# A change to a kernel

A Trainium2 kernel in raw Bass. Each change is traced through the code before it is run; then its result is given, and at the end why.

## The inputs

From the reference program:

~~~python
D_MODEL = 2048
BATCH = 1
SEQ = 256
DEPTH = 1
PLE_DIM = 256
A_HEADS = 16
A_KV_GROUPS = 4
A_REP = A_HEADS // A_KV_GROUPS
HEAD_DIM = 64
A_WIDTH = A_HEADS * HEAD_DIM
A_KV_WIDTH = A_KV_GROUPS * HEAD_DIM
CMP_LEN = 32
CMP_STRIDE = 16
CMP_RATIO = CMP_LEN // CMP_STRIDE
SEL_BLOCK = 64
SEL_TOP_N = 16
WINDOW = 512
Q_BLOCK = 128
FORCE_BONUS = 1000.0
B_WIDTH = D_MODEL // 2
B_GROUPS = 8
B_GROUP_DIM = B_WIDTH // B_GROUPS
B_CHUNK = 128
N_BRANCHES = 2
NEG = -1e30
EPS = 1e-6
IN_SPLITS = [A_WIDTH,
             6 * A_KV_WIDTH,
             3 * A_HEADS,
             A_WIDTH,
             2 * B_WIDTH,
             B_WIDTH,
             N_BRANCHES * D_MODEL]
IN_WIDTH = int(sum(IN_SPLITS))
SPLIT_IDX = [int(c) for c in np.cumsum(IN_SPLITS)[:-1]]
DEPTH_2 = 2
N_META = 16
GRID_W = 64
EPS_2 = 1e-5
N_EVEN = (DEPTH_2 + 1) // 2
N_ODD = DEPTH_2 // 2
SSD_HEAD_DIM = 64
SSD_WIDTH = D_MODEL
SSD_HEADS = SSD_WIDTH // SSD_HEAD_DIM
SSD_GROUPS = 8
SSD_STATE = 128
def setup_inputs(seed=0):
    out = dict(first_inputs(seed))
    for name, value in second_inputs(seed + 1).items():
        if name != "x":
            out[name + "_2"] = value
    return out
def setup_inputs(seed=0):
    import zlib
    import numpy as np
    out = dict(_drawn_inputs(seed))
    spreads = {}
    factors = {'cmp_pe_k': 8.0,
     'cmp_w1_k': 3.673,
     'cmp_w2_k': 3.627,
     'cmp_pe_v': 5.703,
     'ln_v_g': 7.526,
     'ln_v_b': 8.0,
     'sgu_b': 4.974,
     'e_norm_g_2': 3.155,
     'e_conv_b_2': 3.18,
     'e_ssd_norm_g_2': 4.87,
     'e_dw_b_2': 7.323,
     'e_ln_g_2': 8.0,
     'e_ln_b_2': 8.0,
     'o_norm_g_2': 8.0,
     'o_rpb_2': 8.0,
     'final_norm_g_2': 22.166,
     'e_D_2': 37.911}
    for name, (base, spread) in spreads.items():
        noise = np.random.default_rng([zlib.crc32(name.encode()), seed]).standard_normal(out[name].shape)
        drawn = base * np.exp(spread * noise) if base else spread * noise
        out[name] = __import__('jax').numpy.asarray(drawn.astype(out[name].dtype))
    for name, factor in factors.items():
        out[name] = (out[name] * factor).astype(out[name].dtype)
    return out
~~~

## The kernel

This version passes the check below. Parts that the changes do not touch are left out, as marked.

~~~python
from contextlib import ExitStack
import concourse.bass as bass
from concourse import mybir
F = mybir.dt.float32
R = mybir.dt.float32r
ALU = mybir.AluOpType
ACT = mybir.ActivationFunctionType
AX = mybir.AxisListType
ds = bass.ds
P = 128
D = 2048
DT = D // P
# ... lines 13 to 70 left out
_SPLITS = [("h1", 4), ("p", 1), ("oa1", 4), ("ob1", 4), ("merged", 4), ("x1", 4), ("h2", 4), ("h2s", 4), ("ya", 4),
           ("yb", 4), ("h3", 4), ("o3", 4)]
SPL = {}
# ... lines 74 to 91 left out
class Steps:
    def __init__(self, eng, sem):
        self.eng, self.sem, self.n = eng, sem, 0
    def do(self, ins):
        ins.then_inc(self.sem, 1)
        self.n += 1
    def sync(self, back=0):
        self.eng.wait_ge(self.sem, self.n - back)
def build(nc, A, out):
    with ExitStack() as ctx:
# ... lines 102 to 111 left out
        MH = sb("op_hi", [P, DT, T2], R)
        ML = sb("op_lo", [P, DT, T2], R)
# ... lines 114 to 128 left out
        ps = ctx.enter_context(nc.psum_tensor("ps", [P, 8, 512], F))
        def ar(off, *dims):
# ... lines 131 to 133 left out
            assert off + n <= AN, (off, dims)
            v = arena[:, off:off + n]
# ... lines 136 to 196 left out
        PH, PL = MH[:, 6:8, 0:S1], ML[:, 6:8, 0:S1]
# ... lines 198 to 239 left out
        def both(b, step, lo, n, o=slice(0, P)):
# ... lines 241 to 272 left out
        wide = [r[:, :].rearrange("p (t n) -> p t n", t=8) for r in raw]
        hi8 = [r[:, :].rearrange("p (t n) -> p t n", t=8) for r in whi]
        lo8 = [r[:, :].rearrange("p (t n) -> p t n", t=8) for r in wlo]
        landed = [S(f"chunk_landed_{i}") for i in range(RING)]
        hi_ready, half_done = S("hi_ready"), S("half_done")
        lo_sem = {"dve": S("lo_dve"), "pool": S("lo_pool")}
        acc_free = S("acc_free")
        src_ready, mh_ready, ml_ready = S("src_ready"), S("mh_ready"), S("ml_ready")
        def half_view(buf, c, n):
            name = STREAM_OF[c]
            if name in NARROW:
                w = 8 * NARROW[name]
                return buf[:, n * w:(n + 1) * w]
            if name == "ple":
                return buf[:, :].rearrange("p (t n) -> p t n", t=2)[:, :, 512 * n:512 * n + 512]
            return buf[:, :].rearrange("p (t n) -> p t n", t=8)[:, :, P * n:P * n + P]
        def lo_wait(eng, c, n):
            who, count = LO[2 * c + n]
            eng.wait_ge(lo_sem[who], count)
        def raw_free(eng, c):
            for who in ("dve", "pool"):
                counts = [LO[2 * c + n][1] for n in range(2) if LO[2 * c + n][0] == who]
                if counts:
                    eng.wait_ge(lo_sem[who], max(counts))
        def load_chunk(sp_eng, s, i, dst, src):
            c = s.c0 + i
            if c >= RING:
                raw_free(sp_eng, c - RING)
            sp_eng.dma_start(dst, src).then_inc(landed[c % RING], 16)
        def load_stream(sp_eng, name, between=None):
            s = ST[name]
            w, col, row = SRC[name]
            per = s.chunks // s.pairs
            for i in range(s.chunks):
                r = row + 8 * (i % per)
                at = col + 256 * (i // per)
                load_chunk(sp_eng, s, i, wide[(s.c0 + i) % RING], w[:, r:r + 8, at:at + 256])
                if between is not None:
                    between(i)
        def split_hi(act, c, n):
            if c >= CHUNKS:
                return
            if n == 0:
                act.wait_ge(landed[c % RING], 16 * (c // RING + 1))
            if c >= 2:
                same = KIND[c] == KIND[c - 2]
                act.wait_ge(half_done, 2 * c + n - 3 if same else 2 * c - 2)
            nc.scalar.activation(half_view(whi[c % 2], c, n), half_view(raw[c % RING], c, n), ACT.Copy).then_inc(hi_ready, 1)
        def split_lo(eng, kind, c, n):
            if c >= CHUNKS or LO[2 * c + n][0] != kind:
                return
            own = nc.vector if kind == "dve" else nc.gpsimd
            eng.wait_ge(hi_ready, 2 * c + n + 1)
            own.tensor_tensor(half_view(wlo[c % 2], c, n), half_view(raw[c % RING], c, n), half_view(whi[c % 2], c, n).bitcast(F),
                              ALU.subtract).then_inc(lo_sem[kind], 1)
        def halves(eng, kind, c):
            for n in range(2):
                if kind == "act":
                    split_hi(eng, c, n)
                else:
                    split_lo(eng, kind, c, n)
        def pair_wait(eng, s, j):
            eng.wait_ge(half_done, 2 * (s.c0 + (j + 1) * s.chunks // s.pairs))
        def stream_side(eng, kind, name, evac=None, extra=None, pre=None):
            s = ST[name]
            per = s.chunks // s.pairs
            for i in range(s.chunks):
                if pre is not None:
                    pre(i)
                halves(eng, kind, s.c0 + i + 2)
                if (i + 1) % per == 0 and evac is not None:
                    j = i // per
                    pair_wait(eng, s, j)
                    evac(j, (s.p0 + j) % 2)
                if extra is not None:
                    extra(i)
        def multiply(pe, s, i, n, NT, off=0, tile0=0, need=None):
            cpp = s.chunks // s.pairs
            c = s.c0 + i
            j = i // cpp
# ... lines 353 to 376 stand in the diff
            for i in range(lo, s.chunks if hi is None else hi):
                for n in range(2):
                    multiply(pe, s, i, n, NT, off, tile0, need)
        def narrow(pe, name, n, NT):
            s = ST[name]
            c = s.c0
            pe.wait_ge(acc_free, s.p0 - 1)
            for h in range(2):
                lo_wait(pe, c, h)
            wh = whi[c % 2][:, 0:DT * n].rearrange("p (t n) -> p t n", t=DT)
            wl = wlo[c % 2][:, 0:DT * n].rearrange("p (t n) -> p t n", t=DT)
            o = ps[0:n, 2 * (s.p0 % 2), 0:NT]
            for t in range(DT):
                xh, xl = MH[:, t, 0:NT], ML[:, t, 0:NT]
                nc.tensor.matmul(o, wh[:, t, :], xh, start=(t == 0), stop=False)
                nc.tensor.matmul(o, wh[:, t, :], xl, start=False, stop=False)
                mm = nc.tensor.matmul(o, wl[:, t, :], xh, start=False, stop=(t == DT - 1))
            mm.then_inc(half_done, 2)
        def pairof(par):
            return slice(2 * par, 2 * par + 2)
        def split_op_act(act, name, src, hi, per, free_at=0, only=None):
            g0, n = SPL[name]
            if free_at:
                act.wait_ge(half_done, 2 * free_at)
            for g in range(n) if only is None else [only]:
                act.wait_ge(src_ready, g0 + g + 1)
                nc.scalar.activation(hi(g), src(g), ACT.Copy).then_inc(mh_ready, 1)
        def split_op_dve(dve, name, src, hi, lo, g):
            g0, n = SPL[name]
            dve.wait_ge(mh_ready, g0 + g + 1)
            nc.vector.tensor_tensor(lo(g), src(g), hi(g).bitcast(F), ALU.subtract).then_inc(ml_ready, 1)
        def h1_psum(g):
            return ps[:, 2 * g:2 * g + 2, :].rearrange("p b (a n) -> p (b a) n", a=2)
        def op(t, NT, n=4, tile0=0, off=0):
            return lambda g: t[:, tile0 + n * g:tile0 + n * (g + 1), off:off + NT]
        norm_sq, norm_ms, norm_rt = S("norm_sq"), S("norm_ms"), S("norm_rt")
        NORM = {n: i for i, n in enumerate(["cf"])}
        sq_done, sq_used, sq_total = S("sq_done"), S("sq_used"), S("sq_total")
        def hi_scaled(act, name, src, row, g, free_at):
            g0, _ = SPL[name]
            act.wait_ge(half_done, 2 * free_at)
            act.wait_ge(src_ready, g0 + g + 1)
            for t in range(4 * g, 4 * g + 4):
                x = src(t)
                ins = nc.scalar.activation(MH[:, t, 0:x.shape[-1]], x, ACT.Copy, scale=PC[:, t, row:row + 1])
            ins.then_inc(mh_ready, 1)
        def lo_scaled(dve, name, src, row, g):
            g0, _ = SPL[name]
            dve.wait_ge(mh_ready, g0 + g + 1)
            for t in range(4 * g, 4 * g + 4):
                x = src(t)
                NT = x.shape[-1]
                ins = nc.vector.scalar_tensor_tensor(out=ML[:, t, 0:NT], in0=x, scalar=PC[:, t, row:row + 1],
                                                     in1=MH[:, t, 0:NT].bitcast(F), op0=ALU.mult, op1=ALU.subtract)
            ins.then_inc(ml_ready, 1)
        def square_pair(act, e, j, src):
            if j >= 3:
                act.wait_ge(sq_used, 7 * e + j - 2)
            nc.scalar.activation(SQZ[:, 0 if j == 0 else 1 + j % 2, :, 0:src.shape[-1]], src, ACT.Square).then_inc(sq_done, 1)
        def sum_pair(dve, e, j, NT):
            dve.wait_ge(sq_done, 8 * e + j + 1)
            if j >= 2:
                dve.wait_ge(sq_used, 7 * e + j - 1)
            nc.vector.tensor_tensor(SQZ[:, 0, :, 0:NT], SQZ[:, 0, :, 0:NT], SQZ[:, 1 + j % 2, :, 0:NT], ALU.add).then_inc(sq_used, 1)
        def total_pe(pe, e, bank, NT):
            pe.wait_ge(sq_used, 7 * e + 7)
            for k in range(2):
                mm = nc.tensor.matmul(ps[:, bank, 0:NT], ones[:, :], SQZ[:, 0, k, 0:NT], start=(k == 0), stop=(k == 1))
            mm.then_inc(sq_total, 1)
        block = ctx.enter_context(nc.Block())
        @block.sync
        def _(sp_eng):
            nc.sync.dma_start(NGR, bass.AP(A["norm_g"].tensor, 0, [[0, 1], [S1, 8], [1, S1]])).then_inc(S("norm_g_landed"), 16)
            for tt in range(2):
                nc.sync.dma_start(xnat[:, tt], A["x"][0, P * tt:P * tt + P, :]).then_inc(S(f"x_landed_{tt}"), 16)
            for n in ("kvc", "qa", "qb", "kvs"):
                load_stream(sp_eng, n)
            s = ST["gate"]
            load_chunk(sp_eng, s, 0, raw[s.c0 % RING][:, 0:DT * 48].rearrange("p (t n) -> p t n", t=DT),
                       W_in[:, :, C_GATE:C_ZA])
# ... lines 457 to 520 left out
        def _(pool):
# ... lines 522 to 616 left out
            pool.wait_ge(ml_ready, sum(SPL["merged"]))
# ... lines 618 to 648 left out
            pool.wait_ge(ml_ready, sum(SPL["h3"]))
# ... lines 650 to 677 left out
        def _(act):
# ... lines 679 to 707 left out
            for g_ in range(4):
                act.wait_ge(S("h1_psum"), g_ + 1)
                nc.scalar.activation(op(MH, S1)(g_), h1_psum(g_), ACT.Copy).then_inc(mh_ready, 1)
# ... lines 711 to 763 left out
            for m in range(mg.chunks):
                if m == 31:
                    split_op_act(act, "p", lambda gg: pT, lambda gg: PH, 1, mg.end - 1)
                    for j in range(3):
                        split_op_act(act, "oa1", op(ZA, S1, 2), op(MH, S1, 2), 4, mg.end - 1, only=j)
# ... lines 769 to 804 left out
            for i in range(2):
# ... lines 806 to 811 left out
                if i == 1:
                    split_op_act(act, "oa1", op(ZA, S1, 2), op(MH, S1, 2), 4, s.end, only=3)
                halves(act, "act", s.c0 + i + 2)
            def ob1_hi(i):
                if i < 4:
                    split_op_act(act, "ob1", op(ZB, S1, 2), op(MH, S1, 2, 8), 4, ST["ple"].end, only=i)
            side("upa", extra=ob1_hi)
            def merged_early(i):
                if i in (2, 4):
                    split_op_act(act, "merged", op(GA, S1), op(MH, S1), 4, ST["upa"].end, only=i // 2 - 1)
            side("upb", extra=merged_early)
            for gq in range(2, 4):
                split_op_act(act, "merged", op(GA, S1), op(MH, S1), 4, ST["upb"].end, only=gq)
            def x1_early(i):
                if i == 15:
                    for gq in range(2):
                        split_op_act(act, "x1", op(RES, S1, off=META), op(MH, S1), 4, ST["out1"].end - 1, only=gq)
            side("out1", pre=x1_early)
            for gq in range(2, 4):
                split_op_act(act, "x1", op(RES, S1, off=META), op(MH, S1), 4, ST["out1"].end, only=gq)
# ... lines 832 to 843 left out
            def h2_hi(gq, free_at):
                g0, _ = SPL["h2"]
                act.wait_ge(half_done, 2 * free_at)
                act.wait_ge(S("gains_ready"), 1)
                act.wait_ge(src_ready, g0 + gq + 1)
                nc.scalar.activation(MH[:, 4 * gq:4 * gq + 4, 0:META], MEG[:, 4 * gq:4 * gq + 4], ACT.Copy)
                for t in range(4 * gq, 4 * gq + 4):
                    ins = nc.scalar.activation(MH[:, t, META:T2], RES[:, t, META:T2], ACT.Copy, scale=FEG[:, t:t + 1])
                ins.then_inc(mh_ready, 1)
# ... lines 853 to 889 left out
            def h2s_early(i):
                if i == 15:
                    for gq in range(2):
                        split_op_act(act, "h2s", op(H2S, T2), op(MH, T2), 4, ST["gg"].end - 1, only=gq)
# ... lines 894 to 899 left out
            for gq in range(2, 4):
                split_op_act(act, "h2s", op(H2S, T2), op(MH, T2), 4, ST["gg"].end, only=gq)
# ... lines 902 to 1015 left out
            def yb_early(i):
                if i == 15:
                    for gq in range(2):
                        split_op_act(act, "yb", op(GU, T2), op(MH, T2), 4, ST["oa"].end - 1, only=gq)
            side("oa", extra=cf_steps, pre=yb_early)
            for gq in range(2, 4):
                split_op_act(act, "yb", op(GU, T2), op(MH, T2), 4, ST["oa"].end, only=gq)
# ... lines 1023 to 1084 left out
            for i in range(SH + 6, SH + 16):
                if i == SH + 15:
                    for gq in range(2):
                        split_op_act(act, "o3", op(QO, S1), op(MH, S1), 4, z3.end - 1, only=gq)
# ... lines 1089 to 1093 left out
            for gq in range(2, 4):
                split_op_act(act, "o3", op(QO, S1), op(MH, S1), 4, z3.end, only=gq)
# ... lines 1096 to 1113 left out
        def _(dve):
# ... lines 1115 to 1134 left out
            def h1_lo(g_):
                dve.wait_ge(mh_ready, g_ + 1)
                V.tensor_tensor(op(ML, S1)(g_), h1_psum(g_), op(MH, S1)(g_).bitcast(F), ALU.subtract).then_inc(ml_ready, 1)
# ... lines 1138 to 1271 left out
            for m in range(mg.chunks):
                if m == 31:
                    split_op_dve(dve, "p", lambda gg: pT, lambda gg: PH, lambda gg: PL, 0)
                    for gq in range(3):
                        split_op_dve(dve, "oa1", op(ZA, S1, 2), op(MH, S1, 2), op(ML, S1, 2), gq)
# ... lines 1277 to 1348 left out
            def merged_lo(gq):
                split_op_dve(dve, "merged", op(GA, S1), op(MH, S1), op(ML, S1), gq)
            one("ple")
            split_op_dve(dve, "oa1", op(ZA, S1, 2), op(MH, S1, 2), op(ML, S1, 2), 3)
            halves(dve, "dve", ST["ple"].end + 1)
            dve.wait_ge(S("ga_sig"), 1)
            def ob1_lo(i):
                if 1 <= i < 5:
                    split_op_dve(dve, "ob1", op(ZB, S1, 2), op(MH, S1, 2, 8), op(ML, S1, 2, 8), i - 1)
# ... lines 1358 to 1361 left out
            def add_res(NT, off=0, name=None):
                def evac(j, par):
                    r = RES[:, tl(j), off:off + NT]
# ... lines 1365 to 1371 left out
            def x1_lo(gq):
                split_op_dve(dve, "x1", op(RES, S1, off=META), op(MH, S1), op(ML, S1), gq)
# ... lines 1374 to 1394 left out
            def h2_lo(gq):
                g0, _ = SPL["h2"]
                dve.wait_ge(mh_ready, g0 + gq + 1)
                V.tensor_tensor(ML[:, 4 * gq:4 * gq + 4, 0:META], MEG[:, 4 * gq:4 * gq + 4], MH[:, 4 * gq:4 * gq + 4, 0:META].bitcast(F), ALU.subtract)
                for t in range(4 * gq, 4 * gq + 4):
                    ins = V.scalar_tensor_tensor(out=ML[:, t, META:T2], in0=RES[:, t, META:T2], scalar=FEG[:, t:t + 1],
                                                 in1=MH[:, t, META:T2].bitcast(F), op0=ALU.mult, op1=ALU.subtract)
                ins.then_inc(ml_ready, 1)
# ... lines 1403 to 1454 left out
            def times(dst, name, NT, per=2, base=0):
# ... lines 1456 to 1545 left out
            def h2s_lo(gq):
                split_op_dve(dve, "h2s", op(H2S, T2), op(MH, T2), op(ML, T2), gq)
# ... lines 1548 to 1757 left out
            def yb_early(i):
                if i == 15:
                    for gq in range(2):
                        split_op_dve(dve, "yb", op(GU, T2), op(MH, T2), op(ML, T2), gq)
            side("oa", oa_add, extra=cf_steps, pre=yb_early)
            for gq in range(2, 4):
                split_op_dve(dve, "yb", op(GU, T2), op(MH, T2), op(ML, T2), gq)
# ... lines 1765 to 1789 left out
            def scaled(dst, j, p, off, NT, by=1.0):
                V.scalar_tensor_tensor(out=dst[:, tl(j), 0:NT], in0=ps[:, pairof(p % 2), 0:NT], scalar=by,
                                       in1=rstd[:, off:off + NT].unsqueeze(1).to_broadcast([P, 2, NT]),
# ... lines 1793 to 1865 left out
            for i in range(SH + 6, SH + 16):
# ... lines 1867 to 1871 left out
                if i == SH + 14:
                    for gq in range(2):
                        split_op_dve(dve, "o3", op(QO, S1), op(MH, S1), op(ML, S1), gq)
            for k in (6, 7):
                gate_o(k)
            for gq in range(2, 4):
                split_op_dve(dve, "o3", op(QO, S1), op(MH, S1), op(ML, S1), gq)
# ... lines 1879 to 1917 left out
        def _(pe):
# ... lines 1919 to 1954 left out
            for i in range(4):
                stream_pe(pe, "kvc", need="h1", lo=i, hi=i + 1)
# ... lines 1957 to 2104 left out
            pe.wait_ge(ml_ready, sum(SPL["p"]))
            for i in range(2):
                c = s.c0 + i
                wh = whi[c % 2][:, :].rearrange("p (t n) -> p t n", t=2)
                wl = wlo[c % 2][:, :].rearrange("p (t n) -> p t n", t=2)
                for j in range(4):
# ... lines 2111 to 2114 left out
                    for n in range(2):
                        o = ps[:, 2 * ((s.p0 + pr) % 2) + n, 0:S1]
                        cc = slice((2 * j + n) * P, (2 * j + n + 1) * P)
                        for k in range(2):
                            T.matmul(o, wh[:, k, cc], PH[:, k, :], start=(k == 0), stop=False)
                            T.matmul(o, wh[:, k, cc], PL[:, k, :], start=False, stop=False)
                            mm = T.matmul(o, wl[:, k, cc], PH[:, k, :], start=False, stop=(k == 1))
                    mm.then_inc(half_done if j % 2 == 1 else S("ple_even_psum"), 1)
            stream_pe(pe, "upa", need="oa1")
            stream_pe(pe, "upb", tile0=8, need="ob1")
            stream_pe(pe, "out1", need="merged")
            stream_pe(pe, "pgate", need="x1", hi=3)
# ... lines 2127 to 2129 left out
            stream_pe(pe, "gv", NT=T2, need="h2", hi=2)
# ... lines 2131 to 2134 left out
            stream_pe(pe, "gv", NT=T2, need="h2", lo=2)
# ... lines 2136 to 2150 left out
            stream_pe(pe, "xs", NT=T2, need="h2s")
# ... lines 2152 to 2206 left out
            for i in range(ST["oa"].chunks):
                stream_pe(pe, "oa", NT=T2, need="ya", lo=i, hi=i + 1)
# ... lines 2209 to 2218 left out
            stream_pe(pe, "ob", NT=T2, need="yb")
# ... lines 2220 to 2229 left out
            for i in range(ST["v"].chunks):
                stream_pe(pe, "v", NT=T2, need="h3", lo=i, hi=i + 1)
# ... lines 2232 to 2265 left out
            def odd_half(i, n):
                if i >= kq.chunks:
                    multiply(pe, z3, i - kq.chunks, n, S1, off=META)
                elif i % 4 < 2:
                    multiply(pe, kq, i, n, T2)
                else:
                    multiply(pe, kq, i, n, S1, off=META)
# ... lines 2273 to 2296 left out
            for i in range(ST["o3"].chunks):
                stream_pe(pe, "o3", NT=S1, need="o3", lo=i, hi=i + 1)
# ... lines 2299 to 2320 left out
~~~

## The check

Each version is built for the chip and then run in the instruction-level simulator with its race detector on. The run must end, and the outputs must be finite and agree with the reference within bounds. A version can fail by a data race, a semaphore race, a deadlock, NaN or inf, wrong values, a read of memory that it has not written, or a refusal by the build. The simulator fills memory that was never written with NaN and refuses most reads of bytes that still belong to an earlier tile. The race detector takes semaphore waits and drains, with what follows from them, as order. Queue order serves between TensorE's matmuls and transposes, except in the row-tile case below; on another engine it does not order a compute instruction's write after an earlier compute instruction's read, whatever the distance. It also counts as data races, when nothing orders them, two engines on one PSUM bank and 32-partition quadrant, reads included; two matmuls from different row tiles of one tiling mode into one bank and quadrant; and two Pool instructions in which different Q7 cores both read or both write the same 16 partitions, the cores being counted from each operand's start partition. A wait on an engine's compute instruction covers its earlier compute instructions. Most reads of SBUF or PSUM bytes last written under another tensor's name are refused, padding included.

## Change 1, to the kernel above

~~~diff
--- before.py
+++ after.py
@@ -353,24 +353,27 @@
             b = 2 * ((s.p0 + j) % 2)
             if n == 0 and i % cpp == 0 and s.p0 + j >= 2:
                 pe.wait_ge(acc_free, s.p0 + j - 1)
-            pe.wait_ge(hi_ready, 2 * c + n + 1)
-            for k in range(8):
-                t = tile0 + 8 * (i % cpp) + k
+            o = ps[:, b + n, 0:NT]
+            def group_wait(sem, t):
                 if need is not None and n == 0 and j == 0:
                     g0, groups = SPL[need]
                     per = 8 * cpp // groups
                     if (t - tile0) % per == 0:
-                        pe.wait_ge(ml_ready, g0 + (t - tile0) // per + 1)
-                wh = hi8[c % 2][:, k, n * P:(n + 1) * P]
-                xh, xl = MH[:, t, off:off + NT], ML[:, t, off:off + NT]
-                o = ps[:, b + n, 0:NT]
-                nc.tensor.matmul(o, wh, xh, start=(i % cpp == 0 and k == 0), stop=False)
-                nc.tensor.matmul(o, wh, xl, start=False, stop=False)
+                        pe.wait_ge(sem, g0 + (t - tile0) // per + 1)
+            pe.wait_ge(hi_ready, 2 * c + n + 1)
+            for k in range(8):
+                t = tile0 + 8 * (i % cpp) + k
+                group_wait(mh_ready, t)
+                nc.tensor.matmul(o, hi8[c % 2][:, k, n * P:(n + 1) * P], MH[:, t, off:off + NT], start=(i % cpp == 0 and k == 0), stop=False)
+            for k in range(8):
+                t = tile0 + 8 * (i % cpp) + k
+                group_wait(ml_ready, t)
+                nc.tensor.matmul(o, hi8[c % 2][:, k, n * P:(n + 1) * P], ML[:, t, off:off + NT], start=False, stop=False)
             lo_wait(pe, c, n)
             for k in range(8):
                 t = tile0 + 8 * (i % cpp) + k
-                wl = lo8[c % 2][:, k, n * P:(n + 1) * P]
-                mm = nc.tensor.matmul(o, wl, MH[:, t, off:off + NT], start=False, stop=(i % cpp == cpp - 1 and k == 7))
+                mm = nc.tensor.matmul(o, lo8[c % 2][:, k, n * P:(n + 1) * P], MH[:, t, off:off + NT],
+                                      start=False, stop=(i % cpp == cpp - 1 and k == 7))
             mm.then_inc(half_done, 1)
         def stream_pe(pe, name, NT=S1, off=0, tile0=0, need=None, lo=0, hi=None):
             s = ST[name]
~~~

### Trace

**Step 1. The diff, in order.** There is one hunk, inside `multiply`.
- `o = ps[:, b + n, 0:NT]` is hoisted above the loops; the bank is the same.
- `group_wait(sem, t)` keeps the condition `need is not None and n == 0 and j == 0` and the count `g0 + (t - tile0) // per + 1`, with the semaphore now a parameter.
- The single loop (hi·hi, then hi·lo, per tile) becomes two loops. The first runs 8 matmuls over `MH` behind `mh_ready`, and the second runs 8 over `ML` behind `ml_ready`.
- The third loop (`lo8` by `MH`) only inlines `wl`. `lo_wait` and `half_done` stay.

No shape, dtype or buffer is new. The touched objects are `ps`, `MH`, `ML`, `hi8`, `lo8`, `mh_ready` and `ml_ready`.

**Step 2. Accumulation order and flags.** Is the start flag still on the first matmul of the group? In chunk i=0, k=0 of loop one has `start=(i % cpp == 0 and k == 0)`, and it is the first matmul issued to bank `b + n`. All others have `start=False`, and `stop` stays on the last k of the third loop at `i % cpp == cpp - 1`. With cpp = 2, chunk 1 of a pair starts nothing and adds. The same 24 products per half are summed in another fp32 order, which is a rounding-size change. `mm` is the last matmul of the third loop, and matmuls complete in program order, so `half_done` still covers the whole half. This closes.

**Step 3. Does `mh_ready` carry the same numbering as `ml_ready`?** `split_op_act` increments `mh_ready` once per group. `split_op_dve` waits `mh_ready >= g0 + g + 1` and then increments `ml_ready` once. `h1_lo` waits `g_ + 1`; `h2_lo` and `lo_scaled` use `g0 + ... + 1`. So the count that `group_wait(mh_ready, t)` uses is the one the lo side already relies on. `MH` for group g is written before that increment: in `h2_hi` and `hi_scaled` it sits on the last activation of the group, and a wait on an engine's compute instruction covers its earlier compute instructions. The operand reads close for `MH`, and `ML` keeps its own wait.

**Step 4. The waits by hand, for need="h1".** `("h1", 4)` is first in `_SPLITS`, so g0 = 0, groups = 4, and with cpp = 2, per = 4. For i=0, n=0:
- `hi_ready >= 1`, which the ACT weight split satisfies;
- loop one: t=0 waits `mh_ready >= 1`, t=4 waits `mh_ready >= 2`;
- loop two: t=0 waits `ml_ready >= 1`, t=4 waits `ml_ready >= 2`.

For i=1, n=0 the counts are 3 and 4. At n=1 and j=1 nothing is waited, and the queue already passed the larger counts. No wait points backwards, so a deadlock is not suggested: DVE needs only `mh_ready` for its part, and ACT needs only `S("h1_psum")`.

**Step 5. What else did the old `ml_ready` wait order?** Formerly the first matmul of the stream came after `ml_ready >= 1`, so the lo split of group 0 had finished before PE wrote anything. The question is whether that split reads something PE writes.

For h1 the source is PSUM:
`return ps[:, 2 * g:2 * g + 2, :].rearrange("p b (a n) -> p (b a) n", a=2)`.
Group 0 lives in banks 0 and 1, group 1 in 2 and 3, group 2 in 4 and 5, group 3 in 6 and 7. ACT reads it in `nc.scalar.activation(op(MH, S1)(g_), h1_psum(g_), ACT.Copy).then_inc(mh_ready, 1)`. DVE reads it again in
`dve.wait_ge(mh_ready, g_ + 1)` / `V.tensor_tensor(op(ML, S1)(g_), h1_psum(g_), op(MH, S1)(g_).bitcast(F), ALU.subtract).then_inc(ml_ready, 1)`.

The matmul target is `b = 2 * ((s.p0 + j) % 2)`. `kvc` is the first stream loaded, and its pair 0 goes to banks 0 and 1 if `s.p0` is 0. The `ST` table is left out. With an odd p0 the target would be banks 2 and 3, group 1's source, which the old first wait of `ml_ready >= 1` would not have protected; the passing version therefore points to an even p0. Under either parity the target still holds an h1 group that DVE reads.

**Step 6. Following the first trip after the change.** ACT finishes group 0 and `mh_ready` becomes 1. That one value releases two instructions:
- DVE: `h1_lo(0)` reads banks 0 and 1, all 128 partitions.
- PE: loop one, k=0 writes `ps[:, 0, 0:NT]` with start=True, after `mh_ready >= 1`.

PE waits `ml_ready >= 1` only in loop two, after loop one has issued up to eight matmuls into bank 0. Does another wait order them? `acc_free` is skipped, because `s.p0 + j >= 2` is false at p0 = 0, j = 0. `hi_ready >= 1` comes from ACT, and `split_hi` for c = 0 waits only on `landed`, nothing of DVE. The loop `stream_pe(pe, "kvc", need="h1", lo=i, hi=i + 1)` adds no wait in its printed lines. PE lines 1919 to 1954 are left out; nothing printed there orders PE after `h1_lo(0)`.

So a PE write and a DVE read of one bank, in every quadrant, are unordered. The Trainium skill's page on PSUM says that two engines on one bank and 32-partition quadrant at once raise a collision, and the check counts that as a data race. The bytes overlap too: columns 0:256 of bank 0 hold the first tile of h1, so the lo part could be taken from an overwritten source.

**Step 7. Do other streams share this?** For p, oa1, ob1, merged, x1, h2s, yb and o3 the printed sources are SBUF tiles (`ZA`, `ZB`, `GA`, `RES`, `H2S`, `GU`, `QO`), not the accumulator banks, and their PSUM pairs are gated by `acc_free`. The h1 chunks 2 and 3 write banks 2 and 3 only after chunk 1 waited `ml_ready >= 4`, so that pair is safe. Bank 1 (n=1) is written after loop two of n=0 waited `ml_ready >= 2`. The exposure is bank 0 in chunk 0.

**Step 8. Weighing.** Flags, counts, operand readiness and progress all close. The removed order is the one between DVE's second read of the h1 banks and PE's first accumulation into them: `mh_ready` releases both. Wrong ML values are a possible consequence, depending on timing, but the missing order exists on every schedule, so the race detector should report it first. The forecast is a data race on PSUM bank 0 between the first `kvc` matmul and `h1_lo(0)`.

Verdict before the run: it fails with a data race (chance of passing: 4 in 100).

### Result

The version failed with a data race.

~~~text
PsumBankConflict: PSUM bank conflict (core 0): PE WRITE(ps) and the earlier DVE READ(ps) both use PSUM bank 0, partitions 0-31, and nothing orders them: the earlier instruction is DVE instruction #14 and engine PE is only synchronized with DVE instructions through #13.
Prior Instruction I-4573 : DVE TensorTensor wait:S[mh_ready]>=1 out=[dt.float32r@op_lo_set:[[4352, 128], [272, 4], [1, 256]]] in=[dt.float32@ps_set:[[4096, 128], [1, 1024]], dt.float32@op_hi_set:[[4352, 128], [272, 4], [1, 256]]] op=AluOpType.subtract  update:S[ml_ready]++1
Current Instruction I-9453 :  PE Matmult wait:S[mh_ready]>=1 out=[dt.float32@ps_set:[[4096, 128], [1, 256]]] in=[dt.float32r@op_hi_set:[[4352, 128], [1, 256]], dt.float32r@whi0_set:[[2048, 128], [1, 128]]] start_tensor_calc=True stop_tensor_calc=False tile_size=(128, 128) tile_position=(0, 0) 
~~~

## Trying a fix

Step 6 found it. Current I-9453 is the first `kvc` matmul, writing bank 0 after `mh_ready >= 1`. Prior I-4573, DVE instruction #14, is `h1_lo(0)`, still reading `h1_psum(0)`. PE must wait for its `ml_ready` increment before that write.

~~~diff
--- before.py
+++ after.py
@@ -365,4 +365,6 @@
                 t = tile0 + 8 * (i % cpp) + k
                 group_wait(mh_ready, t)
+                if need == "h1" and t == 0:
+                    group_wait(ml_ready, t)
                 nc.tensor.matmul(o, hi8[c % 2][:, k, n * P:(n + 1) * P], MH[:, t, off:off + NT], start=(i % cpp == 0 and k == 0), stop=False)
             for k in range(8):
~~~

The added wait is `ml_ready >= 1` at i=0, n=0, t=0, before any write to bank 0. `h1_lo(0)` needs only `mh_ready >= 1`, so no cycle arises. Bank 1 follows `ml_ready >= 2`, and banks 2 and 3 follow `ml_ready >= 4`. The two-loop order remains. The risk is a later stream whose removed first `ml_ready` wait protected a PSUM read in left-out lines; `acc_free` likely covers those. Chance of passing: 80 in 100.

The patched version passed the check.

The run confirms that `ml_ready >= 1` before the first `kvc` matmul closes the race; the patched version was not run on a chip. The patch cures the fault. It gives up only the overlap with `h1_lo(0)` of that first matmul and of the matmuls queued behind it; later h1 groups and the other streams keep the early start. The forecast's `acc_free` remark guesses at left-out lines. The printed code shows no other place to mend.

## Why change 1 failed

The deciding rule comes from the message and from the Trainium skill's PSUM page: two engines on one bank and quadrant at once collide. Before the change, the wait on `ml_ready` ahead of the first matmul was also the permission to overwrite the source. A chip can be harmed (not run): an error status and wrong reads when they overlap, or, with no overlap, a lo part computed from h1 already overwritten.

The trace in hindsight. Step 6 decided it, by setting `mh_ready` at 1 as the one value that releases both `h1_lo(0)` and the `start=True` matmul. Step 4's counts hold. Step 5 inferred an even `s.p0`, and step 6 took it as 0, because the `ST` table is left out; bank 0 in the message settles the parity. Step 6 could not see the opening lines of the PE block, and "only synchronized with DVE instructions through #13" settles that they do not order PE after `h1_lo(0)`, which is instruction #14. Step 7's clearance of the other streams rests on partly unprinted definitions, such as `pT`; the patched version leaves those streams, `p` apart, on `mh_ready` and passed, which supports it.

To carry over. When a wait is swapped for an earlier semaphore so that matmuls start sooner, check whether the old wait also covered the last access by another engine to the PSUM bank those matmuls write, not only the readiness of their operands.
